# MoE crowding threshold set from the slot capacity, with tidying of semaphore declarations and the latent RMS scratch index

A Trainium2 kernel in raw Bass, reviewed for correctness before it was run.

## The reference

~~~python
import math
import jax, jax.numpy as jnp
from jax import lax
import numpy as np
D_MODEL = 1024
BATCH = 1
SEQ = 256
DEPTH = 2
D_MIX = D_MODEL
GROUP_W = D_MIX // 4
MLA_HEADS = 4
MLA_NOPE = 64
MLA_ROPE = 32
MLA_V = GROUP_W // MLA_HEADS
MLA_Q_LORA = 192
MLA_KV_LORA = 128
ML_HEADS = 4
ML_DH = GROUP_W // ML_HEADS
ML_CHUNK = 64
SC_CH = GROUP_W
SC_WIDTH = 3
DF_HEADS = 4
DF_V = GROUP_W // DF_HEADS
DF_DK = DF_V // 2
Q_BLOCK = 128
ROPE_THETA = 10000.0
N_EXPERTS = 16
N_GROUPS = 4
E_PER_GROUP = N_EXPERTS // N_GROUPS
TOPK_GROUPS = 1
TOP_K = 2
D_EXPERT = 256
DN_ALPHA = (2 * DEPTH) ** 0.25
DN_BETA = (8 * DEPTH) ** -0.25
LN_EPS = 1e-5
RMS_EPS = 1e-6
IN_SIZES = (
    MLA_Q_LORA, MLA_KV_LORA, MLA_ROPE,
    GROUP_W, GROUP_W, GROUP_W, ML_HEADS, ML_HEADS, GROUP_W,
    SC_CH, SC_CH, SC_CH,
    2 * DF_HEADS * DF_DK, 2 * DF_HEADS * DF_DK, DF_HEADS * DF_V,
)
IN_COLS = sum(IN_SIZES)
kernel_name = "hybrid_mla_mlstm_conv_diffattn_grouped_moe"
def layer_norm(x):
    xf = x.astype(jnp.float32)
    mu = jnp.mean(xf, -1, keepdims=True)
    var = jnp.mean(jnp.square(xf - mu), -1, keepdims=True)
    return ((xf - mu) * lax.rsqrt(var + LN_EPS)).astype(x.dtype)
def rms_norm(x, g):
    xf = x.astype(jnp.float32)
    y = xf * lax.rsqrt(jnp.mean(xf * xf, -1, keepdims=True) + RMS_EPS)
    return y.astype(x.dtype) * g
def rope_tables(seq, dim):
    inv = 1.0 / (ROPE_THETA ** (jnp.arange(0, dim, 2, dtype=jnp.float32) / dim))
    ang = jnp.arange(seq, dtype=jnp.float32)[:, None] * inv[None, :]
    return jnp.cos(ang), jnp.sin(ang)
def apply_rope(x, cos, sin):
    x1, x2 = jnp.split(x, 2, axis=-1)
    cos = cos.astype(x.dtype)
    sin = sin.astype(x.dtype)
    return jnp.concatenate([x1 * cos - x2 * sin, x1 * sin + x2 * cos], axis=-1)
def split_cols(z):
    idx, acc = [], 0
    for sz in IN_SIZES[:-1]:
        acc += sz
        idx.append(acc)
    return jnp.split(z, idx, axis=-1)
def causal_block_attention(q, k, v, scale):
    b, g, s, dk = q.shape
    nb = s // Q_BLOCK
    qb = q.reshape(b, g, nb, Q_BLOCK, dk).transpose(2, 0, 1, 3, 4)
    key_pos = jnp.arange(s)
    def one_block(args):
        q_blk, start = args
        sc = jnp.einsum('bgqd,bgkd->bgqk', q_blk, k).astype(jnp.float32) * scale
        q_pos = start + jnp.arange(Q_BLOCK)
        sc = jnp.where(key_pos[None, :] <= q_pos[:, None], sc, -jnp.inf)
        p = jax.nn.softmax(sc, axis=-1).astype(v.dtype)
        return jnp.einsum('bgqk,bgkd->bgqd', p, v)
    out = lax.map(one_block, (qb, jnp.arange(nb) * Q_BLOCK))
    return out.transpose(1, 2, 0, 3, 4).reshape(b, g, s, v.shape[-1])
def mla_mixer(p_q, p_kv, k_rope, g_q, g_kv, w_uq, w_ukv, cos, sin):
    b, s, _ = p_q.shape
    q = (rms_norm(p_q, g_q) @ w_uq).reshape(b, s, MLA_HEADS, MLA_NOPE + MLA_ROPE).transpose(0, 2, 1, 3)
    kv = (rms_norm(p_kv, g_kv) @ w_ukv).reshape(b, s, MLA_HEADS, MLA_NOPE + MLA_V).transpose(0, 2, 1, 3)
    q_nope, q_pe = q[..., :MLA_NOPE], q[..., MLA_NOPE:]
    k_nope, v = kv[..., :MLA_NOPE], kv[..., MLA_NOPE:]
    q_pe = apply_rope(q_pe, cos, sin)
    k_pe = apply_rope(k_rope[:, None], cos, sin)
    qf = jnp.concatenate([q_nope, q_pe], -1)
    kf = jnp.concatenate([k_nope, jnp.broadcast_to(k_pe, k_nope.shape[:-1] + (MLA_ROPE,))], -1)
    o = causal_block_attention(qf, kf, v, (MLA_NOPE + MLA_ROPE) ** -0.5)
    return o.transpose(0, 2, 1, 3).reshape(b, s, MLA_HEADS * MLA_V)
def mlstm_mixer(q, k, v, i_pre, f_pre, o_pre):
    f32 = jnp.float32
    b, s, _ = q.shape
    L = ML_CHUNK
    nc = s // L
    def heads(t):
        return t.reshape(b, nc, L, ML_HEADS, ML_DH).transpose(0, 3, 1, 2, 4).astype(f32)
    def gates(t):
        return t.reshape(b, nc, L, ML_HEADS).transpose(0, 3, 1, 2).astype(f32)
    qh = heads(q) * (ML_DH ** -0.5)
    kh = heads(k)
    vh = heads(v)
    ig = gates(i_pre)
    lf = jax.nn.log_sigmoid(gates(f_pre))
    bcum = jnp.cumsum(lf, axis=-1)
    causal = jnp.tril(jnp.ones((L, L), dtype=bool))
    dmat = bcum[..., :, None] - bcum[..., None, :] + ig[..., None, :]
    dmat = jnp.where(causal, dmat, -jnp.inf)
    g_tot = bcum[..., -1]
    w_end = g_tot[..., None] - bcum + ig
    m_loc = jnp.max(w_end, axis=-1)
    a_end = jnp.exp(w_end - m_loc[..., None])
    c_loc = jnp.einsum('bhcl,bhcld,bhcle->bhcde', a_end, kh, vh)
    n_loc = jnp.einsum('bhcl,bhcld->bhcd', a_end, kh)
    def step(carry, inp):
        c_st, n_st, m_st = carry
        g, ml, cl, nl = inp
        m_new = jnp.maximum(g + m_st, ml)
        a = jnp.exp(g + m_st - m_new)
        bb = jnp.exp(ml - m_new)
        c_new = a[..., None, None] * c_st + bb[..., None, None] * cl
        n_new = a[..., None] * n_st + bb[..., None] * nl
        return (c_new, n_new, m_new), (c_st, n_st, m_st)
    init = (jnp.zeros((b, ML_HEADS, ML_DH, ML_DH), f32),
            jnp.zeros((b, ML_HEADS, ML_DH), f32),
            jnp.zeros((b, ML_HEADS), f32))
    xs = (jnp.moveaxis(g_tot, 2, 0), jnp.moveaxis(m_loc, 2, 0),
          jnp.moveaxis(c_loc, 2, 0), jnp.moveaxis(n_loc, 2, 0))
    _, (c_prev, n_prev, m_prev) = lax.scan(step, init, xs)
    c_prev = jnp.moveaxis(c_prev, 0, 2)
    n_prev = jnp.moveaxis(n_prev, 0, 2)
    m_prev = jnp.moveaxis(m_prev, 0, 2)
    inter_log = bcum + m_prev[..., None]
    m_j = jnp.maximum(inter_log, jnp.max(dmat, axis=-1))
    a_inter = jnp.exp(inter_log - m_j)
    a_intra = jnp.exp(dmat - m_j[..., None])
    s_qk = jnp.einsum('bhcjd,bhcsd->bhcjs', qh, kh) * a_intra
    num = (a_inter[..., None] * jnp.einsum('bhcjd,bhcde->bhcje', qh, c_prev)
           + jnp.einsum('bhcjs,bhcse->bhcje', s_qk, vh))
    den = a_inter * jnp.einsum('bhcjd,bhcd->bhcj', qh, n_prev) + jnp.sum(s_qk, axis=-1)
    h = num / jnp.maximum(jnp.abs(den), jnp.exp(-m_j))[..., None]
    h = h.transpose(0, 2, 3, 1, 4).reshape(b, s, ML_HEADS * ML_DH)
    return (jax.nn.sigmoid(o_pre.astype(f32)) * h).astype(q.dtype)
def short_conv_mixer(b_gate, c_gate, h, w_conv):
    u = c_gate * h
    y = lax.conv_general_dilated(u, w_conv[:, None, :], window_strides=(1,),
                                 padding=[(SC_WIDTH - 1, 0)],
                                 dimension_numbers=('NWC', 'WIO', 'NWC'),
                                 feature_group_count=SC_CH)
    return b_gate * y
def diff_attn_mixer(q, k, v, lq1, lk1, lq2, lk2, g_sub, lambda_init, cos, sin):
    b, s, _ = q.shape
    qh = q.reshape(b, s, 2 * DF_HEADS, DF_DK).transpose(0, 2, 1, 3)
    kh = k.reshape(b, s, 2 * DF_HEADS, DF_DK).transpose(0, 2, 1, 3)
    vh = v.reshape(b, s, DF_HEADS, DF_V).transpose(0, 2, 1, 3)
    qh = apply_rope(qh, cos, sin)
    kh = apply_rope(kh, cos, sin)
    v2 = jnp.repeat(vh, 2, axis=1)
    o = causal_block_attention(qh, kh, v2, DF_DK ** -0.5).reshape(b, DF_HEADS, 2, s, DF_V)
    lam = (jnp.exp(jnp.sum(lq1 * lk1).astype(jnp.float32))
           - jnp.exp(jnp.sum(lq2 * lk2).astype(jnp.float32)) + lambda_init)
    o = o[:, :, 0] - lam.astype(o.dtype) * o[:, :, 1]
    o = rms_norm(o, g_sub) * (1.0 - lambda_init)
    return o.transpose(0, 2, 1, 3).reshape(b, s, DF_HEADS * DF_V)
def grouped_moe(u, w_router, b_router, w1, w3, w2):
    b, s, d = u.shape
    t = u.reshape(b * s, d)
    scores = jax.nn.sigmoid((t @ w_router).astype(jnp.float32))
    sel = scores + b_router.astype(jnp.float32)
    grp_score = jnp.sum(lax.top_k(sel.reshape(-1, N_GROUPS, E_PER_GROUP), 2)[0], axis=-1)
    _, gidx = lax.top_k(grp_score, TOPK_GROUPS)
    gmask = jnp.any(gidx[..., None] == jnp.arange(N_GROUPS), axis=1)
    emask = jnp.repeat(gmask, E_PER_GROUP, axis=1)
    _, eidx = lax.top_k(jnp.where(emask, sel, -jnp.inf), TOP_K)
    w = jnp.take_along_axis(scores, eidx, axis=1)
    w = w / jnp.sum(w, axis=-1, keepdims=True)
    gates = jnp.sum(jax.nn.one_hot(eidx, N_EXPERTS, dtype=jnp.float32) * w[..., None], axis=1)
    h = jax.nn.silu(jnp.einsum('td,edf->tef', t, w1)) * jnp.einsum('td,edf->tef', t, w3)
    y = jnp.einsum('tef,efd->td', h * gates.astype(h.dtype)[..., None], w2)
    return y.reshape(b, s, d)
def setup_inputs(seed: int = 0) -> dict:
    key = jax.random.key(seed)
    ks = iter(jax.random.split(key, 32))
    f32 = jnp.float32
    L = DEPTH
    def nrm(shape, scale):
        return jax.random.normal(next(ks), shape, f32) * scale
    def gain(shape):
        return 1.0 + nrm(shape, 0.02)
    return {
        "x": nrm((BATCH, SEQ, D_MODEL), 1.0),
        "c": nrm((BATCH, D_MODEL), 1.0),
        "w_ada": nrm((L, D_MODEL, 6 * D_MODEL), 0.5 * D_MODEL ** -0.5),
        "b_ada": nrm((L, 6 * D_MODEL), 0.02),
        "w_in": nrm((L, D_MODEL, IN_COLS), D_MODEL ** -0.5),
        "mla_g_q": gain((L, MLA_Q_LORA)),
        "mla_g_kv": gain((L, MLA_KV_LORA)),
        "mla_w_uq": nrm((L, MLA_Q_LORA, MLA_HEADS * (MLA_NOPE + MLA_ROPE)), MLA_Q_LORA ** -0.5),
        "mla_w_ukv": nrm((L, MLA_KV_LORA, MLA_HEADS * (MLA_NOPE + MLA_V)), MLA_KV_LORA ** -0.5),
        "ml_b_i": nrm((L, ML_HEADS), 0.1),
        "ml_b_f": jnp.linspace(3.0, 6.0, ML_HEADS, dtype=f32)[None, :] + nrm((L, ML_HEADS), 0.1),
        "sc_w": nrm((L, SC_WIDTH, SC_CH), SC_WIDTH ** -0.5),
        "df_lq1": nrm((L, DF_DK), 0.1),
        "df_lk1": nrm((L, DF_DK), 0.1),
        "df_lq2": nrm((L, DF_DK), 0.1),
        "df_lk2": nrm((L, DF_DK), 0.1),
        "df_g": gain((L, DF_V)),
        "w_out": nrm((L, D_MIX, D_MODEL), DN_BETA * D_MIX ** -0.5),
        "ln1_g": gain((L, D_MODEL)),
        "ln1_b": nrm((L, D_MODEL), 0.02),
        "w_router": nrm((D_MODEL, N_EXPERTS), D_MODEL ** -0.5),
        "b_router": nrm((N_EXPERTS,), 0.01),
        "w1": nrm((L, N_EXPERTS, D_MODEL, D_EXPERT), D_MODEL ** -0.5),
        "w3": nrm((L, N_EXPERTS, D_MODEL, D_EXPERT), D_MODEL ** -0.5),
        "w2": nrm((L, N_EXPERTS, D_EXPERT, D_MODEL), DN_BETA * D_EXPERT ** -0.5),
        "ln2_g": gain((L, D_MODEL)),
        "ln2_b": nrm((L, D_MODEL), 0.02),
    }
def reference(x, c, w_ada, b_ada, w_in, mla_g_q, mla_g_kv, mla_w_uq, mla_w_ukv, ml_b_i, ml_b_f,
              sc_w, df_lq1, df_lk1, df_lq2, df_lk2, df_g, w_out, ln1_g, ln1_b,
              w_router, b_router, w1, w3, w2, ln2_g, ln2_b):
    s = x.shape[1]
    cos_a, sin_a = rope_tables(s, MLA_ROPE)
    cos_d, sin_d = rope_tables(s, DF_DK)
    c_act = jax.nn.silu(c)
    for l in range(DEPTH):
        mod = (c_act @ w_ada[l] + b_ada[l])[:, None, :]
        sh1, sc1, g1, sh2, sc2, g2 = jnp.split(mod, 6, axis=-1)
        u = layer_norm(x) * (1.0 + sc1) + sh1
        (a_q, a_kv, a_kr, m_q, m_k, m_v, m_i, m_f, m_o,
         c_b, c_c, c_h, d_q, d_k, d_v) = split_cols(u @ w_in[l])
        y_a = mla_mixer(a_q, a_kv, a_kr, mla_g_q[l], mla_g_kv[l], mla_w_uq[l], mla_w_ukv[l], cos_a, sin_a)
        y_b = mlstm_mixer(m_q, m_k, m_v, m_i + ml_b_i[l], m_f + ml_b_f[l], m_o)
        y_c = short_conv_mixer(c_b, c_c, c_h, sc_w[l])
        lambda_init = 0.8 - 0.6 * math.exp(-0.3 * l)
        y_d = diff_attn_mixer(d_q, d_k, d_v, df_lq1[l], df_lk1[l], df_lq2[l], df_lk2[l], df_g[l],
                              lambda_init, cos_d, sin_d)
        mix = jnp.concatenate([y_a, y_b, y_c, y_d], axis=-1) @ w_out[l]
        x = layer_norm(DN_ALPHA * x + g1 * mix) * ln1_g[l] + ln1_b[l]
        u2 = layer_norm(x) * (1.0 + sc2) + sh2
        ffn = grouped_moe(u2, w_router, b_router, w1[l], w3[l], w2[l])
        x = layer_norm(DN_ALPHA * x + g2 * ffn) * ln2_g[l] + ln2_b[l]
    return x
_drawn_inputs = setup_inputs
def setup_inputs(seed=0):
    import zlib
    import numpy as np
    out = dict(_drawn_inputs(seed))
    spreads = {}
    factors = {'mla_g_q': 8.0,
     'mla_g_kv': 8.0,
     'mla_w_uq': 2.813,
     'ml_b_i': 3.382,
     'df_lq1': 5.457,
     'df_lk1': 4.554,
     'df_lq2': 8.0,
     'df_lk2': 6.02,
     'df_g': 8.0}
    for name, (base, spread) in spreads.items():
        noise = np.random.default_rng([zlib.crc32(name.encode()), seed]).standard_normal(out[name].shape)
        drawn = base * np.exp(spread * noise) if base else spread * noise
        out[name] = __import__('jax').numpy.asarray(drawn.astype(out[name].dtype))
    for name, factor in factors.items():
        out[name] = (out[name] * factor).astype(out[name].dtype)
    return out
~~~

## The kernel before

This version passed the check below.

Parts that the change does not touch are left out, as marked.

~~~python
import math
from contextlib import ExitStack
import concourse.bass as bass
import numpy as np
from concourse import mybir
F32 = mybir.dt.float32
F32R = mybir.dt.float32r
BF16 = mybir.dt.bfloat16
I32 = mybir.dt.int32
ENG = mybir.EngineType
ALU = mybir.AluOpType
ACT = mybir.ActivationFunctionType
AX = mybir.AxisListType
P = 128
D = 1024
S = 256
NT = S // P
KC = D // P
DEPTH = 2
Q_LORA, KV_LORA, ROPE, NOPE = 192, 128, 32, 64
QK = NOPE + ROPE
NH = 4
DV = 64
DK = 32
GW = 256
N_EXP, N_GRP = 16, 4
MOD_W = 32
F_EXP = 256
ALPHA = (2 * DEPTH) ** 0.25
LN_EPS = 1e-5
RMS_EPS = 1e-6
NEG = -1e30
W_IN_TILES = [(0, 256, "a"), (256, 96, "a2"), (2152, 256, "dq"), (2408, 256, "dk"), (2664, 256, "dv"),
              (1120, 264, "gates_o"), (864, 256, "mv"), (352, 256, "mq"), (608, 256, "mk"),
              (1384, 256, "cb"), (1640, 256, "cc"), (1896, 256, "ch")]
NW_IN = len(W_IN_TILES)
W_WIDTH = 264
W_SLOTS = 4
W_HI = 3
W_OUT_TILES = 4
W_TILES = NW_IN + W_OUT_TILES
E_SLOTS = 6
E_WORDS = KC * F_EXP
ADA_W = 1024
ADA_SLOTS = 3
ADA_COLS = 6 * D
ADA_TILES = KC * ADA_COLS // ADA_W
ADA_FIRST = KC * 2 * D // ADA_W
ADA_BETWEEN = {n: range(2 * (n - 1), 2 * n if n < NW_IN - 1 else ADA_TILES - ADA_FIRST) for n in range(1, NW_IN)}
ADA_AHEAD = 4
ADA_LATE = 2 * KC - 2 * ADA_AHEAD
COUNTS = 64
CAP = P
MOE_WORDS = (N_GRP * KC * CAP, N_GRP * D, 2 * S, 2 * S, 2 * S, 2 * S)
N_ARENA = 11080
C_GQ, C_GKV, C_DFG, C_L, C_BI, C_BF, C_SC = 0, 192, 320, 384, 512, 513, 514
N_CUR = 520
K_COS, K_SIN, K_PRIO, K_LI = 0, 2 * ROPE, 4 * ROPE, 4 * ROPE + N_EXP
K_IOTA = K_LI + 2 * DEPTH
N_CONST = K_IOTA + P
# ... lines 61 to 82 left out
def build(nc, a, out):
    ctx = ExitStack()
    with ctx:
        def sb(name, shape, dt=F32):
            return ctx.enter_context(nc.sbuf_tensor(name, shape, dt))
        def sem(name):
            return ctx.enter_context(nc.semaphore(name))
        bank = [ctx.enter_context(nc.psum_tensor(f"bank{i}", [P, 512], F32)) for i in range(8)]
# ... lines 91 to 179 left out
        xn = tmp[:, :].rearrange("p (t n) -> p t n", t=NT)
        t1 = tmp[:, 0:D]
        t2 = tmp[:, D:2 * D]
        qfT = t1[0:QK, :].rearrange("p (h s) -> p h s", h=NH)
        kfT = t2[0:QK, :].rearrange("p (h s) -> p h s", h=NH)
        decay, probT = qf, kf
        conv_y = zA[:, :, :].rearrange("p t n -> p (t n)")[:, 0:512].rearrange("p (c s) -> p c s", c=2)
        pT0 = prob[:, :, :].rearrange("p a b -> p (a b)")[:, 0:512]
        pT1 = prob[:, :, :].rearrange("p a b -> p (a b)")[0:Q_LORA - P, 512:768]
        moe_at = [sum(MOE_WORDS[:q]) for q in range(len(MOE_WORDS) + 1)]
        assert moe_at[-1] <= N_ARENA and arena_used[0] <= N_ARENA
# ... lines 191 to 201 left out
        x_in = sem("x_in")
        setup = sem("setup")
        im_ready = sem("im_ready")
        c_ready = sem("c_ready")
        acc_zero = sem("acc_zero")
        acc_bias = sem("acc_bias")
        acc_bias_rest = sem("acc_bias_rest")
        w_in_sem = [sem(f"w_loaded{i}") for i in range(W_SLOTS)]
        w_free = sem("w_free")
        e_in_sem = [sem(f"e_loaded{i}") for i in range(E_SLOTS)]
        up_free = sem("up_free")
        down_free = sem("down_free")
        ada_in_sem = [sem(f"ada_loaded{i}") for i in range(ADA_SLOTS)]
        ada_free = sem("ada_free")
        small_in = sem("small_in")
        ln_in = sem("ln_in")
        entry_var, entry_rstd, entry_ready = sem("entry_var"), sem("entry_rstd"), sem("entry_ready")
        entry_chain = sem("entry_chain")
        layer_fin = sem("layer_fin")
        layer_go = sem("layer_go")
        tick = sem("tick")
        out_done = sem("out_done")
        layer_sems = []
        def lsem(name):
            s = sem(name)
            layer_sems.append(s)
            return s
        v = lsem("vector_chain")
        ac = lsem("scalar_chain")
        acc_first, acc_rest = lsem("acc_first"), lsem("acc_rest")
        mod_cols, mcol_ready = lsem("mod_cols"), lsem("mcol_ready")
        var_ready, rstd_ready, xn_ready = lsem("var_ready"), lsem("rstd_ready"), lsem("xn_ready")
        xt_done, ut_act, ut_dve = lsem("xt_done"), lsem("ut_act"), lsem("ut_dve")
        hi_ready, lo_ready, u_split = lsem("hi_ready"), lsem("lo_ready"), lsem("u_split")
        z_done, z_out = lsem("z_done"), lsem("z_out")
        lat_ready, lat_t, lat_act, lat_dve = lsem("lat_ready"), lsem("lat_t"), lsem("lat_act"), lsem("lat_dve")
        gate_t, gate_read = lsem("gate_t"), lsem("gate_read")
        f_ready, lf_ready, rows_ready, rows_t, rows_out = (lsem("f_ready"), lsem("lf_ready"), lsem("rows_ready"),
                                                           lsem("rows_t"), lsem("rows_out"))
        proj_done, q_out, kv_out = lsem("proj_done"), lsem("q_out"), lsem("kv_out")
        d_roped, d_t, d_out = lsem("d_roped"), lsem("d_t"), lsem("d_out")
        qk_ready, qk_t, qT_out, kT_out = lsem("qk_ready"), lsem("qk_t"), lsem("qT_out"), lsem("kT_out")
        lam_dots, lam_exp = lsem("lam_dots"), lsem("lam_exp")
        rows_g, rows_g_out, cols2 = lsem("rows_g"), lsem("rows_g_out"), lsem("cols2")
        s_done, max_ready, p_act, p_dve = lsem("s_done"), lsem("max_ready"), lsem("p_act"), lsem("p_dve")
        decay_ready, pt_done, pt_out, pv_done = lsem("decay_ready"), lsem("pt_done"), lsem("pt_out"), lsem("pv_done")
        o_read = lsem("o_read")
        y_ready, y_t, y_out_act, y_out_dve, conv_ready = (lsem("y_ready"), lsem("y_t"), lsem("y_out_act"),
                                                          lsem("y_out_dve"), lsem("conv_ready"))
        mix_done, ln1_used = lsem("mix_done"), lsem("ln1_used")
        logits, score_ready = lsem("logits"), lsem("score_ready")
        diag_ready, g_ready, h_done, silu_done, h_ready, y_step, sg_done = (
            lsem("diag_ready"), lsem("g_ready"), lsem("h_done"), lsem("silu_done"), lsem("h_ready"),
            lsem("y_step"), lsem("sg_done"))
        moe_done, x_done = lsem("moe_done"), lsem("x_done")
        group_ready, ranks, path_ready, to_slot_ready = (lsem("group_ready"), lsem("ranks"), lsem("path_ready"),
                                                         lsem("to_slot_ready"))
        sorted_done, us_act = lsem("sorted_done"), lsem("us_act")
        turned_back, from_act, from_dve = lsem("turned_back"), lsem("from_act"), lsem("from_dve")
        yg_done, yg_act, yg_dve = lsem("yg_done"), lsem("yg_act"), lsem("yg_dve")
        first_layer_sem = min(s.num for s in layer_sems)
        last_layer_sem = max(s.num for s in layer_sems)
        assert last_layer_sem - first_layer_sem + 1 == len(layer_sems)
        block = ctx.enter_context(nc.Block())
        NMAP = 16
        def end_of_layer(eng, l):
            eng.drain().then_inc(layer_fin, 1)
            eng.wait_ge(layer_go, l + 2)
        @block.sync
        def _(sp):
            sp.dma_start(c_col[:], a["c"].rearrange("b (p k) -> (b p) k", k=KC)).then_inc(c_in, 16)
            sp.dma_start(x_sb[:], a["x"].rearrange("b (t p) d -> (b p) t d", p=P)).then_inc(x_in, 16)
            sp.dma_start(ident_mask[:], a["ident_mask"]).then_inc(ident_in, 16)
            ada = a["w_ada"].rearrange("l (p k) n -> l k p n", k=KC)
            def load_ada(l, k, m, slot, nth):
                sp.wait_ge(ada_free, nth + 1)
                sp.dma_start(ada_ring[slot][:], ada[l, k, :, m * ADA_W:(m + 1) * ADA_W]).then_inc(ada_in_sem[slot], 16)
            def load_w(l, n):
                sp.wait_ge(w_free, l * W_TILES + n + 1)
                if n < NW_IN:
                    c0, width, _ = W_IN_TILES[n]
                    src = a["w_in"].rearrange("l (p k) n -> l p k n", k=KC)[l, :, :, c0:c0 + width]
                else:
                    width = D // W_OUT_TILES
                    c0 = (n - NW_IN) * width
# ... lines 287 to 337 left out
        def _(pool):
# ... lines 339 to 347 left out
            def root(n, cols):
                pool.wait_ge(var_ready, n)
                nc.gpsimd.tensor_tensor(rstd[:, cols], var[:, cols], neg_half[:, cols], ALU.pow).then_inc(rstd_ready, 1)
            def entry_root(n, t):
                pool.wait_ge(entry_var, n)
# ... lines 353 to 381 left out
        def _(act):
# ... lines 383 to 395 left out
            def evict_x(first_bank, cols):
                for t in range(NT):
                    for k in range(KC if t == 0 and cols == 1 else KC // 2):
# ... lines 399 to 401 left out
                        for dst in ((u_raw, u_hi) if cols == 0 else (uT,)):
                            ins = nc.scalar.activation(dst[:, k, t * P:(t + 1) * P],
                                                       bank[first_bank + 2 * t + k // 4][:, c0:c0 + P], ACT.Identity,
                                                       bias=mcol[:, cols, 0, k:k + 1], scale=mcol[:, cols, 1, k:k + 1])
                        ins.then_inc(ut_act, 1)
            with act.Fori(0, DEPTH) as l:
                high_part(l, 0)
# ... lines 409 to 446 left out
                def queries_out():
                    for t in range(NT):
                        act.wait_ge(proj_done, t + 1)
                        nc.scalar.activation(qf[:, t, :], bank[3 if t == 0 else 1][:, 0:NH * QK], ACT.Copy,
                                             scale=QK ** -0.5).then_inc(q_out, 1)
                def d_out_all():
                    for t in range(NT):
# ... lines 454 to 456 left out
                for n, (_, width, kind) in enumerate(W_IN_TILES):
                    for half in range(2):
# ... lines 459 to 464 left out
                        else:
                            dst, scale = dest[kind](half)
                            nc.scalar.activation(dst, src[:, 0:width], ACT.Copy, scale=scale).then_inc(z_out, 1)
                    if n + W_HI < NW_IN:
                        high_part(l, n + W_HI)
# ... lines 470 to 484 left out
                nc.scalar.activation(nr_em[:, 0, :, :], bank[3][:, 0:8].rearrange("p (t h) -> p t h", t=NT), ACT.Copy,
                                     scale=-1.0).then_inc(rows_out, 1)
                for t in range(NT):
                    act.wait_ge(qk_t, t + 1)
                    nc.scalar.activation(qfT[:, :, t * P:(t + 1) * P],
                                         bank[2 + t][0:QK, :].rearrange("p (h s) -> p h s", h=NH), ACT.Copy).then_inc(qT_out, 1)
                for m in range(NMAP):
# ... lines 492 to 498 left out
                    if m < 12:
# ... lines 500 to 505 left out
                        nc.scalar.activation(prob[:, m % 3, P:384], src[:, P:384], ACT.Exp, bias=nmax[:, m, 1:2],
                                             accum_out=ssum[:, m, 1:2]).then_inc(p_act, 1)
                    else:
                        h = m - 12
# ... lines 510 to 521 left out
                for n, (b, c0) in enumerate(((4, 0), (5, 6), (6, 2))):
                    act.wait_ge(y_t, n + 1)
                    nc.scalar.activation(uT[:, c0:c0 + 2, :], bank[b][:, :].rearrange("p (c s) -> p c s", c=2),
                                         ACT.Copy).then_inc(y_out_act, 1)
                evict_x(4, 1)
                act.wait_ge(ln1_used, 1)
# ... lines 528 to 530 left out
                nc.scalar.activation(score[:], bank[0][:, 0:NT * N_EXP].rearrange("p (t e) -> p t e", t=NT),
                                     ACT.Sigmoid).then_inc(score_ready, 1)
                act.wait_ge(path_ready, 1)
                crowded = nc.values_load(path[0:1, 0:1], engines=[ENG.Activation], min_val=0, max_val=1)
                with act.If(crowded < 1):
                    for k in range(KC):
                        act.wait_ge(sorted_done, k + 1)
                        nc.scalar.activation(uTs[:, k, :], bank[k][:, :], ACT.Identity, bias=mcol[:, 1, 0, k:k + 1],
                                             scale=mcol[:, 1, 1, k:k + 1]).then_inc(us_act, 1)
                    def silu_out(g, j):
                        act.wait_ge(h_done, 4 * g + j + 1)
# ... lines 542 to 572 left out
        def _(dve):
            nc.vector.sem_inc(ada_free, ADA_SLOTS)
            V = nc.vector
            chain = [0]
            def link(ins):
                chain[0] += 1
                ins.then_inc(v, 1)
                dve.wait_ge(v, chain[0])
            def ada_step(slot, slot_round, k_col, m):
                dve.wait_ge(ada_in_sem[slot], 16 * slot_round)
                part = mod_acc[:, m * ADA_W:(m + 1) * ADA_W]
                V.scalar_tensor_tensor(out=part, in0=ada_ring[slot][:], scalar=k_col, in1=part,
                                       op0=ALU.mult, op1=ALU.add).then_inc(ada_free, 1)
            dve.wait_ge(ident_in, 16)
            V.tensor_copy(im_bf[:], ident_mask[:]).then_inc(im_ready, 1)
            V.tensor_scalar(before_bf[:], ident_mask[:, P:], 0.0, None, ALU.is_lt).then_inc(im_ready, 1)
            dve.wait_ge(x_in, 16)
            def statistics(t, half):
                V.bn_stats(st[:, t, half, :], x_sb[:, t, half * 512:(half + 1) * 512]).then_inc(v, 1)
                chain[0] += 1
            def variance(t):
                dve.wait_ge(v, chain[0])
                link(V.bn_aggr(mv[:, t, :], st[:, t, :, :].rearrange("p a b -> p (a b)")))
                V.tensor_scalar(var[:, t:t + 1], mv[:, t, 1:2], LN_EPS, None, ALU.add).then_inc(var_ready, 1)
            def normalise(t):
                return V.tensor_scalar(xn[:, t, :], x_sb[:, t, :], mv[:, t, 0:1], rstd[:, t:t + 1], ALU.subtract, ALU.mult)
            def evict_x(first_bank, cols, t):
                for k in range(KC // 2, KC):
                    dve.wait_ge(xt_done, (cols * NT + t + 1) * KC)
                    c0 = (k % 4) * P
                    for dst in ((u_raw, u_hi) if cols == 0 else (uT,)):
                        ins = V.tensor_scalar(dst[:, k, t * P:(t + 1) * P], bank[first_bank + 2 * t + k // 4][:, c0:c0 + P],
                                              mcol[:, cols, 1, k:k + 1], mcol[:, cols, 0, k:k + 1], ALU.mult, ALU.add)
                    ins.then_inc(ut_dve, 1)
            def mod_columns(cols, b):
                V.tensor_copy(mcol[:, cols, 0, :], bank[b][:, 0:KC * MOD_W:MOD_W])
                V.tensor_scalar(mcol[:, cols, 1, :], bank[b][:, KC * MOD_W:2 * KC * MOD_W:MOD_W], 1.0, None, ALU.add).then_inc(mcol_ready, 1)
                dve.wait_ge(mcol_ready, cols + 1)
            def rotate(src, dst, heads, dst_heads=None):
                n = NT * heads * ROPE
                h = ROPE // 2
# ... lines 614 to 625 left out
            def post_norm(t, gate, half_done, nth, ln_wait):
                for half in range(2):
# ... lines 628 to 630 left out
                    link(V.scalar_tensor_tensor(out=x_sb[:, t, part], in0=x_sb[:, t, part], scalar=ALPHA,
                                                in1=xn[:, t, part], op0=ALU.mult, op1=ALU.add))
                    statistics(t, half)
                variance(t)
# ... lines 635 to 638 left out
                return V.scalar_tensor_tensor(out=x_sb[:, t, :], in0=xn[:, t, :], scalar=rstd[:, t:t + 1],
                                              in1=ln_gb[:, 1, :], op0=ALU.mult, op1=ALU.add)
            def entry_variance(t, done):
                for half in range(2):
# ... lines 643 to 646 left out
                dve.wait_ge(entry_chain, done + 3)
                V.tensor_scalar(var[:, t:t + 1], mv[:, t, 1:2], LN_EPS, None, ALU.add).then_inc(entry_var, 1)
            for t in range(NT):
                entry_variance(t, 3 * t)
# ... lines 651 to 653 left out
            with dve.Fori(0, DEPTH) as l:
                chain[0] = 0
                with dve.If(l < 1):
                    dve.wait_ge(c_ready, 1)
                    dve.wait_ge(acc_bias, 16)
                    for n in range(ADA_FIRST):
                        if n >= 2:
                            dve.wait_ge(ada_free, ADA_SLOTS + n - 1)
                        ada_step(n % ADA_SLOTS, n // ADA_SLOTS + 1, c_col[:, n // 2:n // 2 + 1], n % 2)
                dve.drain().then_inc(acc_first, 1)
                dve.wait_ge(mod_cols, 1)
                mod_columns(0, 7)
                def low_part(t):
                    cols = (slice(None), slice(None), slice(t * P, (t + 1) * P))
                    V.tensor_tensor(u_lo[cols], u_raw[cols], u_hi[:].bitcast(F32)[cols], ALU.subtract).then_inc(u_split, 1)
                for t in range(NT):
                    evict_x(0, 0, t)
                    dve.wait_ge(ut_act, (t + 1) * KC // 2)
                    dve.wait_ge(ut_dve, (t + 1) * KC // 2)
                    low_part(t)
                def ada_rest(lo, hi):
                    with dve.If(l < 1):
                        if lo == 0:
                            dve.wait_ge(acc_bias_rest, 16)
                            nc.vector.sem_inc(tick, 1)
                        for q in range(lo, hi):
                            n = ADA_FIRST + q
                            if q >= 4:
                                dve.wait_ge(ada_free, ADA_SLOTS + n - 3)
                            ada_step(n % ADA_SLOTS, n // ADA_SLOTS + 1, c_col[:, q // 4:q // 4 + 1], 2 + q % 4)
                ada_rest(0, 6)
                with dve.If(l > 0):
                    dve.drain().then_inc(acc_rest, 1)
                dve.wait_ge(small_in, 16 * 14 * (l + 1))
                dve.wait_ge(z_out, 4)
                for t in range(NT):
                    for q, (c0, n) in enumerate(((0, Q_LORA), (Q_LORA, KV_LORA))):
                        z = zA[:, t, c0:c0 + n]
                        ins = V.tensor_tensor_reduce(out=t1[:, (2 * t + q) * 192:(2 * t + q) * 192 + n], in0=z, in1=z, scale=1.0 / n, scalar=RMS_EPS, op0=ALU.mult,
                                                     op1=ALU.add, accum_out=var[:, 2 * t + q:2 * t + q + 1])
                ins.then_inc(var_ready, 1)
                dve.wait_ge(var_ready, 1)
                dve.wait_ge(const_in, 16 * 4)
                rotate(zA[:, :, 320:352].unsqueeze(2), kf[:, :, :].rearrange("p t (h c) -> p t h c", h=NH)[:, :, :, NOPE:QK],
                       1, NH).then_inc(v, 1)
                chain[0] += 1
                ada_rest(6, 14)
                dve.wait_ge(rstd_ready, 1)
                for t in range(NT):
                    for q, (c0, n, g) in enumerate(((0, Q_LORA, C_GQ), (Q_LORA, KV_LORA, C_GKV))):
                        z = zA[:, t, c0:c0 + n]
                        ins = V.scalar_tensor_tensor(out=z, in0=z, scalar=rstd[:, 2 * t + q:2 * t + q + 1],
                                                     in1=cur[:, g:g + n], op0=ALU.mult, op1=ALU.mult)
                ins.then_inc(lat_ready, 1)
                for q in range(2):
                    c0 = C_L + 2 * q * DK
                    ins = V.tensor_tensor_reduce(out=rt[:, q * DK:(q + 1) * DK], in0=cur[:, c0:c0 + DK], in1=cur[:, c0 + DK:c0 + 2 * DK],
                                                 scale=1.0, scalar=0.0, op0=ALU.mult, op1=ALU.add, accum_out=lam[:, q:q + 1])
                ins.then_inc(lam_dots, 1)
                dve.wait_ge(z_out, 8)
                dve.wait_ge(v, chain[0])
                qk = zD[:, :, 0:512].rearrange("p t (h r) -> p t h r", h=16)
                rotate(qk, qk, 16).then_inc(d_roped, 1)
                ada_rest(14, 20)
                dve.wait_ge(lat_t, 2)
                V.tensor_copy(pT1, bank[1][0:Q_LORA - P, 0:S]).then_inc(lat_dve, 1)
                dve.wait_ge(gate_t, 1)
                link(V.tensor_scalar(rows[:, 0, :], bank[2][0:NH, S:2 * S], cur[0:NH, C_BF:C_BF + 1], None, ALU.add))
                link(V.tensor_scalar(rows[:, 1, :], rows[:, 0, :], -1.0, None, ALU.mult))
                V.tensor_tensor(rows[:, 1, :], rows[:, 0, :], rows[:, 1, :], ALU.min).then_inc(f_ready, 1)
                dve.wait_ge(lf_ready, 1)
                link(V.scalar_tensor_tensor(out=rows[:, 0, :], in0=rows[:, 0, :], scalar=0.0, in1=rows[:, 1, :],
                                            op0=ALU.min, op1=ALU.subtract))
                link(V.tensor_tensor_scan(rows[:, 2, :], ones_row, rows[:, 0, :], 0.0, ALU.mult, ALU.add))
                link(V.scalar_tensor_tensor(out=rows[:, 1, :], in0=bank[2][0:NH, 0:S], scalar=cur[0:NH, C_BI:C_BI + 1],
                                            in1=rows[:, 2, :], op0=ALU.add, op1=ALU.subtract))
                link(V.tensor_tensor_scan(rows[:, 3, :], ones_row, rows[:, 1, :], 0.0, ALU.mult, ALU.max))
                V.tensor_tensor(rows[:, 2, :], rows[:, 2, :], rows[:, 3, :], ALU.add).then_inc(rows_ready, 1)
                ada_rest(20, 23)
                for t in range(NT):
# ... lines 734 to 750 left out
                for tap in (2, 1, 0):
                    for c in range(2):
# ... lines 753 to 756 left out
                        else:
                            ins = V.scalar_tensor_tensor(out=y[:, c, :], in0=src, scalar=w, in1=y[:, c, :],
                                                         op0=ALU.mult, op1=ALU.add)
                        ins.then_inc(v, 1)
                        chain[0] += 1
                    dve.wait_ge(v, chain[0])
                V.tensor_tensor(uT[:, 4:6, :], y, cbT[:], ALU.mult).then_inc(conv_ready, 1)
                for t in range(NT):
                    dve.wait_ge(qk_t, 3 + t)
# ... lines 766 to 776 left out
                def latent_y():
# ... lines 778 to 780 left out
                    for t in range(NT):
                        ins = V.tensor_tensor(yN[:, t, 0:GW].rearrange("p (h d) -> p h d", h=NH),
                                              bank[6][:, t * GW:(t + 1) * GW].rearrange("p (h d) -> p h d", h=NH),
                                              pair_rows(ssum[:, 0:NH, t], DV), ALU.mult)
                    ins.then_inc(y_ready, 1)
                def diff_y():
                    r = ssum[:, 4:12, :]
# ... lines 788 to 803 left out
                    link(V.tensor_reduce(rt[:, 0:8], sq, AX.X, ALU.add))
                    V.tensor_scalar(var[:, 0:8], rt[:, 0:8], 1.0 / DV, RMS_EPS, ALU.mult, ALU.add).then_inc(var_ready, 1)
                    dve.wait_ge(rstd_ready, 2)
                    link(V.tensor_tensor(od, od, pair_rows(rstd[:, 0:8], DV), ALU.mult))
                    V.tensor_tensor(yN[:, :, 512:768].rearrange("p t (h d) -> p t h d", h=NH),
                                    od.rearrange("p (t h) d -> p t h d", t=NT),
                                    cur[:, C_DFG:C_DFG + DV].unsqueeze(1).unsqueeze(1).to_broadcast([P, NT, NH, DV]),
                                    ALU.mult).then_inc(y_ready, 1)
                def mlstm_y():
                    link(V.tensor_scalar(rden[:], den[:], -1.0, None, ALU.mult))
# ... lines 814 to 822 left out
                    V.tensor_tensor(yN[:, :, 256:512], t1[:, 0:512].rearrange("p (t n) -> p t n", t=NT), sig_o[:],
                                    ALU.mult).then_inc(y_ready, 1)
                for m in range(NMAP + 2):
                    if m < 12:
# ... lines 827 to 832 left out
                    elif m < NMAP:
# ... lines 834 to 837 left out
                        for t, (lo, hi) in enumerate(((0, P), (P, 384))):
                            ins = V.tensor_tensor_reduce(out=prob[:, m % 3, lo:hi], in0=bank[2 * (h % 2) + 1][:, lo:hi],
                                                         in1=decay[:, h % 2, lo:hi], scale=1.0, scalar=0.0, op0=ALU.mult,
                                                         op1=ALU.add, accum_out=den[:, t, h:h + 1])
                        ins.then_inc(p_dve, 1)
                    if m >= 2:
                        w = m - 2
# ... lines 845 to 873 left out
                    normalise(t).then_inc(xn_ready, 1)
                    if t == NT - 1:
                        nc.vector.sem_inc(ln1_used, 1)
                evict_x(4, 1, 1)
                sel = rt[:, 0:32]
                selt = sel.rearrange("p (t e) -> p t e", t=NT)
                selg = sel.rearrange("p (g e) -> p g e", e=4)
                pair = rt[:, 32:80].rearrange("p (g e) -> p g e", e=6)
                gs, gm, ge = rt[:, 80:88], rt[:, 88:90], rt[:, 90:98]
                gst, get = gs.rearrange("p (t g) -> p t g", t=NT), ge.rearrange("p (t g) -> p t g", t=NT)
                ms = rt[:, 98:130]
                one = [rt[:, 130:162], rt[:, 162:194]]
                mx, q1 = rt[:, 194:196], rt[:, 196:198]
                ws, wsum = rt[:, 198:230], rt[:, 230:232]
                grp, earlier, rank, most = rt[:, 232:240], rt[:, 240:248], rt[:, 248:250], rt[:, 250:251]
                prio_g = const[:, K_PRIO + N_EXP - N_GRP:K_PRIO + N_EXP].unsqueeze(1).to_broadcast([P, NT, N_GRP])
                prio_e = const[:, K_PRIO:K_PRIO + N_EXP].unsqueeze(1).to_broadcast([P, NT, N_EXP])
                def te(ap):
                    return ap.rearrange("p (t e) -> p t e", t=NT)
                dve.wait_ge(score_ready, 1)
                link(V.tensor_tensor(selt, score[:], b_rt[:].unsqueeze(1).to_broadcast([P, NT, N_EXP]), ALU.add))
                V.tensor_tensor(pair[:, :, 0:3], selg[:, :, 0:3], selg[:, :, 1:4], ALU.add)
                V.tensor_tensor(pair[:, :, 3:5], selg[:, :, 0:2], selg[:, :, 2:4], ALU.add)
                link(V.tensor_tensor(pair[:, :, 5:6], selg[:, :, 0:1], selg[:, :, 3:4], ALU.add))
                link(V.tensor_reduce(gs, pair, AX.X, ALU.max))
                link(V.tensor_reduce(gm, gst, AX.X, ALU.max))
                link(V.tensor_tensor(get, gst, pair_rows(gm, N_GRP), ALU.is_equal))
                link(V.tensor_tensor(get, get, prio_g, ALU.mult))
                link(V.tensor_reduce(gm, get, AX.X, ALU.max))
                link(V.tensor_tensor(get, get, pair_rows(gm, N_GRP), ALU.is_equal))
                V.tensor_copy(group_bf[:], get).then_inc(group_ready, 1)
                link(V.tensor_copy(grp, ge))
                link(V.tensor_scalar(ge, ge, -NEG, NEG, ALU.mult, ALU.add))
                dve.wait_ge(ranks, 1)
                link(V.tensor_reduce(most, bank[0][:, COUNTS + 8:COUNTS + 12], AX.X, ALU.max))
                link(V.tensor_tensor(earlier, bank[0][:, COUNTS:COUNTS + 8], grp, ALU.mult))
                V.tensor_scalar(path[0:1, 0:1], most[0:1, :], 100.0, None, ALU.is_gt).then_inc(path_ready, 1)
                link(V.tensor_reduce(rank, earlier.rearrange("p (t g) -> p t g", t=NT), AX.X, ALU.add))
                def choose_experts():
                    link(V.tensor_tensor(ms.rearrange("p (g e) -> p g e", e=4), selg, pair_rows(ge, 4), ALU.add))
                    for r in range(2):
                        link(V.tensor_reduce(mx, te(ms), AX.X, ALU.max))
                        link(V.tensor_tensor(te(one[r]), te(ms), pair_rows(mx, N_EXP), ALU.is_equal))
                        link(V.tensor_tensor(te(one[r]), te(one[r]), prio_e, ALU.mult))
                        link(V.tensor_reduce(q1, te(one[r]), AX.X, ALU.max))
                        link(V.tensor_tensor(te(one[r]), te(one[r]), pair_rows(q1, N_EXP), ALU.is_equal))
                        if r == 0:
                            link(V.scalar_tensor_tensor(out=ms, in0=one[0], scalar=NEG, in1=ms, op0=ALU.mult, op1=ALU.add))
                    link(V.tensor_tensor(one[0], one[0], one[1], ALU.add))
                    link(V.tensor_tensor(te(ws), score[:], te(one[0]), ALU.mult))
                    link(V.tensor_reduce(wsum, te(ws), AX.X, ALU.add))
                    link(V.reciprocal(wsum, wsum))
                    link(V.tensor_tensor(gates[:], te(ws), pair_rows(wsum, N_EXP), ALU.mult))
                def ada_while_sorting():
                    with dve.If(l < DEPTH - 1):
                        for b in range(ADA_AHEAD, 2 * ADA_AHEAD):
                            next_ada(b // 2, b % 2)
                nc.vector.sem_inc(h_ready, 2)
                dve.wait_ge(path_ready, 1)
                crowded = nc.values_load(path[0:1, 0:1], engines=[ENG.DVE], min_val=0, max_val=1)
                links = chain[0]
                with dve.If(crowded < 1):
                    for t in range(NT):
                        for g in range(N_GRP):
                            ins = V.tensor_scalar(to_slot[:, t, g * CAP:(g + 1) * CAP], const[:, K_IOTA:K_IOTA + CAP],
                                                  rank[:, t:t + 1], grp[:, t * N_GRP + g:t * N_GRP + g + 1],
                                                  ALU.is_equal, ALU.mult)
                    ins.then_inc(to_slot_ready, 1)
                    choose_experts()
                    def gate_move(g, j):
                        for t in range(NT):
                            ins = V.tensor_scalar(gmove[:, j % 2, t * CAP:(t + 1) * CAP],
                                                  to_slot[:, t, g * CAP:(g + 1) * CAP] if isinstance(g, int) else
                                                  to_slot[:, t, bass.ds(g * CAP, CAP)],
                                                  gates[:, t, bass.ds(4 * g + j, 1)], None, ALU.mult)
                        ins.then_inc(diag_ready, 1)
                    def hidden(g, j):
                        done = 4 * g + j + 1
                        dve.wait_ge(silu_done, done)
                        dve.wait_ge(g_ready, done)
                        gate = bank[2][:, (j % 2) * CAP:(j % 2 + 1) * CAP].unsqueeze(1).to_broadcast([P, 2, CAP])
                        V.tensor_tensor(sgate[:, j % 2, :].rearrange("p (c n) -> p c n", c=2),
                                        silu[:, j % 2, :].rearrange("p (c n) -> p c n", c=2), gate,
# ... lines 957 to 991 left out
                with dve.If(crowded > 0):
                    chain[0] = links
                    choose_experts()
                    def expert(i, j):
                        for t in range(NT):
                            ins = V.tensor_scalar(gmove[:, j, t * P:(t + 1) * P], ident, gates[:, t, bass.ds(2 * i + j, 1)],
                                                  None, ALU.mult)
                        ins.then_inc(diag_ready, 1)
                        for c in range(2):
                            s = 2 * j + c
# ... lines 1002 to 1027 left out
        def _(pe):
# ... lines 1029 to 1086 left out
            def turn_gates():
                pe.wait_ge(z_out, 12)
                for q in range(2):
                    for t in range(NT):
                        mm = pe.transpose(bank[2][0:NH, q * S + t * P:q * S + (t + 1) * P], zG[:, t, q * NH:(q + 1) * NH], ident)
                mm.then_inc(gate_t, 1)
            def project_latents():
                pe.wait_ge(lat_act, 1)
# ... lines 1095 to 1192 left out
            def values(m):
# ... lines 1194 to 1200 left out
                elif m < 12:
# ... lines 1202 to 1204 left out
                    if m == 4:
                        pe.wait_ge(y_ready, 1)
                else:
                    h = m - 12
# ... lines 1209 to 1215 left out
            def turn_y(n):
                c0 = (0, 512, 256)[n]
                pe.wait_ge(y_ready, n + 1)
                if n == 0:
                    pe.wait_ge(pt_out, NMAP)
                for c in range(2):
                    for t in range(NT):
                        mm = pe.transpose(bank[4 + n][:, c * S + t * P:c * S + (t + 1) * P],
                                          yN[:, t, c0 + c * P:c0 + (c + 1) * P], ident)
                mm.then_inc(y_t, 1)
            def w_out_step(l, t, s):
                n = NW_IN + s
# ... lines 1228 to 1230 left out
                if t == 0 and s == 0:
                    pe.wait_ge(conv_ready, 1)
                    pe.wait_ge(y_out_act, 3)
                    pe.wait_ge(p_act, 12)
                    pe.wait_ge(p_dve, NH)
# ... lines 1236 to 1370 left out
            with pe.Fori(0, DEPTH) as l:
# ... lines 1372 to 1415 left out
                count_tokens()
                pe.wait_ge(path_ready, 1)
                crowded = nc.values_load(path[0:1, 0:1], engines=[ENG.PE], min_val=0, max_val=1)
                last = N_EXP // 2 - 1
# ... lines 1420 to 1457 left out
_INS = ["x", "c", "w_ada", "b_ada", "w_in", "mla_g_q", "mla_g_kv", "mla_w_uq", "mla_w_ukv", "ml_b_i", "ml_b_f",
        "sc_w", "df_lq1", "df_lk1", "df_lq2", "df_lk2", "df_g", "w_out", "ln1_g", "ln1_b", "w_router", "b_router",
        "w1", "w3", "w2", "ln2_g", "ln2_b"]
def kernel(**inputs):
# ... lines 1462 to 1467 left out
    for name, arr in arrays.items():
        aps[name[3:]] = nc.dram_tensor(name, arr.shape, mybir.dt.from_np(arr.dtype), kind="ExternalInput").ap()
    out = nc.dram_tensor("out_0", (1, S, D), F32, kind="ExternalOutput").ap()
# ... lines 1471 to 1474 left out
~~~

## The change

The change tidies the kernel and ties the choice of MoE path to the real capacity. A routing group may hold up to `CAP` = 128 tokens before the dense fallback is taken, instead of the literal 100. Two layer semaphores without users, `gate_read` and `y_out_dve`, are dropped. The scratch offset of the latent sum of squares is written with `Q_LORA`.

~~~diff
--- before.py
+++ after.py
@@ -234,9 +234,9 @@
         xt_done, ut_act, ut_dve = lsem("xt_done"), lsem("ut_act"), lsem("ut_dve")
         hi_ready, lo_ready, u_split = lsem("hi_ready"), lsem("lo_ready"), lsem("u_split")
         z_done, z_out = lsem("z_done"), lsem("z_out")
         lat_ready, lat_t, lat_act, lat_dve = lsem("lat_ready"), lsem("lat_t"), lsem("lat_act"), lsem("lat_dve")
-        gate_t, gate_read = lsem("gate_t"), lsem("gate_read")
+        gate_t = lsem("gate_t")
         f_ready, lf_ready, rows_ready, rows_t, rows_out = (lsem("f_ready"), lsem("lf_ready"), lsem("rows_ready"),
                                                            lsem("rows_t"), lsem("rows_out"))
         proj_done, q_out, kv_out = lsem("proj_done"), lsem("q_out"), lsem("kv_out")
         d_roped, d_t, d_out = lsem("d_roped"), lsem("d_t"), lsem("d_out")
@@ -245,10 +245,9 @@
         rows_g, rows_g_out, cols2 = lsem("rows_g"), lsem("rows_g_out"), lsem("cols2")
         s_done, max_ready, p_act, p_dve = lsem("s_done"), lsem("max_ready"), lsem("p_act"), lsem("p_dve")
         decay_ready, pt_done, pt_out, pv_done = lsem("decay_ready"), lsem("pt_done"), lsem("pt_out"), lsem("pv_done")
         o_read = lsem("o_read")
-        y_ready, y_t, y_out_act, y_out_dve, conv_ready = (lsem("y_ready"), lsem("y_t"), lsem("y_out_act"),
-                                                          lsem("y_out_dve"), lsem("conv_ready"))
+        y_ready, y_t, y_out_act, conv_ready = lsem("y_ready"), lsem("y_t"), lsem("y_out_act"), lsem("conv_ready")
         mix_done, ln1_used = lsem("mix_done"), lsem("ln1_used")
         logits, score_ready = lsem("logits"), lsem("score_ready")
         diag_ready, g_ready, h_done, silu_done, h_ready, y_step, sg_done = (
             lsem("diag_ready"), lsem("g_ready"), lsem("h_done"), lsem("silu_done"), lsem("h_ready"),
@@ -688,10 +687,11 @@
                 dve.wait_ge(z_out, 4)
                 for t in range(NT):
                     for q, (c0, n) in enumerate(((0, Q_LORA), (Q_LORA, KV_LORA))):
                         z = zA[:, t, c0:c0 + n]
-                        ins = V.tensor_tensor_reduce(out=t1[:, (2 * t + q) * 192:(2 * t + q) * 192 + n], in0=z, in1=z, scale=1.0 / n, scalar=RMS_EPS, op0=ALU.mult,
-                                                     op1=ALU.add, accum_out=var[:, 2 * t + q:2 * t + q + 1])
+                        c1 = (2 * t + q) * Q_LORA
+                        ins = V.tensor_tensor_reduce(out=t1[:, c1:c1 + n], in0=z, in1=z, scale=1.0 / n,
+                                                     scalar=RMS_EPS, op0=ALU.mult, op1=ALU.add, accum_out=var[:, 2 * t + q:2 * t + q + 1])
                 ins.then_inc(var_ready, 1)
                 dve.wait_ge(var_ready, 1)
                 dve.wait_ge(const_in, 16 * 4)
                 rotate(zA[:, :, 320:352].unsqueeze(2), kf[:, :, :].rearrange("p t (h c) -> p t h c", h=NH)[:, :, :, NOPE:QK],
@@ -906,9 +906,9 @@
                 link(V.tensor_scalar(ge, ge, -NEG, NEG, ALU.mult, ALU.add))
                 dve.wait_ge(ranks, 1)
                 link(V.tensor_reduce(most, bank[0][:, COUNTS + 8:COUNTS + 12], AX.X, ALU.max))
                 link(V.tensor_tensor(earlier, bank[0][:, COUNTS:COUNTS + 8], grp, ALU.mult))
-                V.tensor_scalar(path[0:1, 0:1], most[0:1, :], 100.0, None, ALU.is_gt).then_inc(path_ready, 1)
+                V.tensor_scalar(path[0:1, 0:1], most[0:1, :], float(CAP), None, ALU.is_gt).then_inc(path_ready, 1)
                 link(V.tensor_reduce(rank, earlier.rearrange("p (t g) -> p t g", t=NT), AX.X, ALU.add))
                 def choose_experts():
                     link(V.tensor_tensor(ms.rearrange("p (g e) -> p g e", e=4), selg, pair_rows(ge, 4), ALU.add))
                     for r in range(2):
~~~

## The check

The check is the build for the chip, then a run in the instruction-level simulator with its race detector on. The run must end, and the outputs must be finite and agree with the reference within bounds. The ways it can end:

A. it passes
B. a data race: two accesses to the same memory (SBUF, PSUM or DRAM) that nothing orders, a PSUM bank conflict among them
C. a semaphore race: a wait that different increments can meet, or an increment or clear that is not ordered with a wait and can change what the wait sees
D. deadlock or hang: instructions wait on each other for ever, whether the build finds the cycle, the simulator stops, or the run times out
E. NaN or inf turns up in an output or on the way
F. wrong values: finite, but they differ from the reference by more than the check allows
G. a read of memory that was never written or still holds another tile's data, or an access out of bounds
H. the build refuses the kernel: no space, an operand or instruction that the hardware rules do not allow, or a check of the builder such as low-precision accumulation
I. the chip stops the program with an error

## The review, before the run

**Path threshold, the only change of behaviour.** `path` is now 1 when `most > float(CAP)`. `most` is the maximum of four token counts read from `bank[0][:, COUNTS + 8:COUNTS + 12]`. These are small integers, exact in fp32, so a count of 128 compares false and 129 compares true.

The boundary case is a group of exactly 128. `before_bf` is made with `ALU.is_lt` against 0.0 on the second half of `ident_mask`. With a causal mask that half is negative only strictly above the diagonal, so the rank counts earlier tokens exclusively and runs 0..127.

`to_slot[:, t, g * CAP:(g + 1) * CAP]` compares rank with `const[:, K_IOTA:K_IOTA + CAP]`. `N_CONST = K_IOTA + P` leaves exactly 128 iota columns. A full group therefore fills all 128 slots and drops nobody. Four groups give 512 columns, which is one fp32 PSUM bank (`bank[k][:, :]` into `uTs[:, k, :]`). Nothing visible in the sorted path is sized to 100.

**Who reads `path`.** The writer increments `path_ready`. The ACT, PE and DVE code each runs `wait_ge(path_ready, 1)` before `values_load`, so all three take the same branch. The next layer's write comes after `end_of_layer`, which drains each engine and waits for `layer_go`. `most` is produced under `link`, so the comparison does not read it stale.

**Layers that change branch.** Only a layer whose largest group lies in 101..128 moves from the dense path to the sorted one. Inside a branch, the DVE chain count restarts from `links` before the second path, and `choose_experts` emits the same links in both.

The persistent semaphores (`up_free`, `down_free`, `ada_free`, `e_loaded*`) must advance equally on either path. Much of that code is not shown. This change does not touch it, and a mismatch there would be an older fault. This place deserves the least trust: if neither layer took the sorted path before, the change would expose code that the earlier pass never ran. The same holds for numerics, because the sorted path gathers and scatters through matmuls and rounds differently.

**Removed semaphores.** In the visible code the gate rows are ordered by `gate_t`, then `f_ready`, `lf_ready`, `rows_ready`. DVE reads `bank[2]` before `rows_ready`, and no visible line waits on `gate_read`.

The turned mixer outputs go through ACT only: `then_inc(y_out_act, 1)` runs three times against `pe.wait_ge(y_out_act, 3)`. The convolution part has `conv_ready`. No increment or wait is deleted by the diff. A leftover use in a hidden line would be a plain `NameError` at build.

The assertion `last_layer_sem - first_layer_sem + 1 == len(layer_sems)` still holds. Both names leave the list and the allocation together, so the numbers stay contiguous for a clear by range.

**Scratch index.** `c1 = (2 * t + q) * Q_LORA` equals the old `* 192`. The last slice is 576..704, inside the 1024 columns of `t1`. The four slices are disjoint: starts 0, 192, 384, 576 with widths 192, 128, 192, 128. `accum_out` still goes to `var[:, 2 * t + q]`, and `var_ready` is incremented once after the last of the four. The new local `c1` shadows nothing that a visible line reads.

**Checked and safe.**
- `float(CAP)` is an ordinary fp32 immediate, like 100.0 before it.
- Partition ranges and dtypes of the changed instructions are unchanged.
- No buffer, bank assignment or DMA moves.
- Fewer semaphores cannot exceed the number available.

**Doubt with numbers.** The mean group size is 256 / 4 = 64. The shared shift terms skew the groups, so a maximum above 100 in one layer is possible. Such a layer would then run the sorted path, whose ranks and slots have been shown to fit up to 128. A maximum of 129 or more still falls back as before, and 100 or less behaves identically.

Chances: A 0.89, B 0.02, C 0.01, D 0.02, E 0.01, F 0.03, G 0.005, H 0.01, I 0.005.

Forecast: A

## The result

The version passed the check.

## Which parts matter

Each of these was run through the same check:

- the change without its part at lines 238 to 238 (from `gate_t, gate_read = lsem("gate_t"), lsem("gate_read")`) of the kernel before: passed the check
- the change without its part at lines 249 to 250 (from `y_ready, y_t, y_out_act, y_out_dve, conv_ready = (lsem("y_ready"), lse`) of the kernel before: passed the check
- the change without its part at lines 692 to 693 (from `ins = V.tensor_tensor_reduce(out=t1[:, (2 * t + q) * 192:(2 * t + q) *`) of the kernel before: passed the check

## Why

The change has four parts, and only the threshold can alter which path runs or what is computed; dropping the two semaphores can renumber others. Three further runs each put one of the other parts back (the `gate_read` line, the `y_out_dve` lines, the scratch index), and all three passed. The new threshold was therefore in force in all four passing runs. The literal `100.0` is covered by the kernel before, which also passed.

**A full group fits its slots.** `path` is 1 only when `most` exceeds `float(CAP)`, so the sorted path now admits groups of up to 128 tokens. The slots are built from `const[:, K_IOTA:K_IOTA + CAP]` and written to `to_slot[:, t, g * CAP:(g + 1) * CAP]`. `N_CONST = K_IOTA + P` provides exactly 128 iota columns. Four groups make 512 columns, one fp32 bank, which the eviction `bank[k][:, :]` reads whole into `uTs[:, k, :]`. The arena entry `N_GRP*KC*CAP` is 4096 words, which is 8 chunks of 512. No visible extent was sized to 100.

Two slips would have broken this. Comparing against 129 would admit a group with one token more than it has slots. Ranks that counted the token itself would run 1..128, and against an iota starting at 0 a group of exactly 128 would lose its last token. The old limit of 100 would have hidden the second slip.

**The count is exact and fresh.** The groups are 0/1 values in `group_bf`, and the counts come out of PSUM as small integers, so 128 and 129 are told apart. `dve.wait_ge(ranks, 1)` stands before the reduction. `link(V.tensor_reduce(most, ...))` waits for its own increment, and another link follows, before the comparison reads `most`. `link(V.tensor_reduce(rank, ...))` closes `rank` before `to_slot` uses it.

**All shown engines take one branch.** ACT, DVE and PE each run `wait_ge(path_ready, 1)` and then `values_load(path[0:1, 0:1], ...)`. They read one word written by one instruction. If an engine had loaded without the wait, it could have chosen the other path and waited for increments that never come.

**DVE link counts survive the branch.** `links = chain[0]` is saved before the first `If`, and `chain[0] = links` restores it before the second. Without the restore, waits in the dense path would include increments that were traced but not executed.

**The removed semaphores had no users.** No visible line waits on or increments `gate_read` or `y_out_dve`, and the build succeeded without the names. The contiguity assertion holds because `lsem` appends to `layer_sems` in the same call that allocates.

**The index is the same number.** `Q_LORA` is 192, so the slices start at 0, 192, 384 and 576. The last ends at 704, inside `t1`.

**What is not settled.** No run reports the group counts. If neither layer's largest group lay in 101..128, the new constant chose the same path as the old one and the pass says little about full groups. A group of exactly 128 is not known to have been tested. The contents of the mask and the iota, which bear on whether ranks and slots start at 0, stand in lines that are not printed.

## On a chip

The pass does not show how either branch behaves on silicon, nor whether the chip's rounding in the router would send a near-tied token to another group and so change which path runs; nothing shown settles this. The skill page on the Vector engine says consecutive instructions on that engine do not by themselves make a read after a write safe, but the `link` after the `most` reduction provides the wait that page asks for.

## The review in hindsight

The forecast was right. The deciding step was the boundary count: 128 compares false, ranks 0..127 meet 128 iota columns, and 129 still falls back. The review also separated the threshold from the three parts that change no computation and remove no visible wait or increment, and the part-out runs agree with that.

One step claimed more than it had. The review wrote that the sorted path's "ranks and slots have been shown to fit up to 128". The slot extents were shown. The exclusive rank rested on "With a causal mask", and the iota's start at 0 was taken without a line. Both are plausible from `ALU.is_lt` and `K_IOTA`, but they were assumptions at exactly the count the change newly admits. The review did say that only a layer whose largest group lies in 101..128 changes path, and called such a layer no more than possible, which limits what a pass proves.

## What to carry to other kernels

When a guard is loosened up to a buffer's capacity, work out the case where the count equals the capacity: whether indices start at 0, whether the comparison is strict, and whether every extent is sized by the capacity. A pass on one set of inputs tests the loosened range only if some count falls in it, so record the counts. For deleted names and rewritten constants, confirm that no wait or increment is left over and that the number is the same.
